# A change to a kernel

A Trainium2 kernel in raw Bass. Each change is traced through the code before it is run; then its result is given, and at the end why.

## The inputs

From the reference program:

~~~python
D_MODEL = 1024
BATCH = 1
SEQ = 128
DEPTH = 2
DEC_BATCH = 1
DEC_SEQ = 256
PAST_LEN = 128
GRID_W = 64
N_MIXERS = 2
N_MLSTM_LAYERS = (DEPTH + 1) // 2
N_ATTN_LAYERS = DEPTH // 2
EPS = 1e-6
M_HEADS = 4
M_DQK = D_MODEL // (2 * M_HEADS)
M_DV = D_MODEL // M_HEADS
M_CHUNK = 128
M_CONV_W = 3
M_QK_DIM = 2 * M_HEADS * M_DQK
M_V_DIM = M_HEADS * M_DV
M_IN_DIM = M_QK_DIM + M_V_DIM + M_V_DIM + 4 * M_HEADS
M_F_BIAS_LO = 3.0
M_F_BIAS_HI = 6.0
A_HEADS = 16
A_KV_HEADS = 4
A_HEAD_DIM = D_MODEL // A_HEADS
A_ROPE_AXIS = A_HEAD_DIM // 2
ROPE_THETA = 10000.0
Q_BLOCK = 128
A_QKV_DIM = (A_HEADS + 2 * A_KV_HEADS) * A_HEAD_DIM
P_HEADS = 8
P_NKEYS = 128
P_NEXPERTS = P_NKEYS * P_NKEYS
P_DKEY = 256
P_TOPK = 16
P_TOKEN_BLOCK = 128
kernel_name = 'hybrid_mlstm_gqa_peer_diffusion_step'
~~~

The reference program's inputs, by name, type and shape:

~~~text
x_prompt: float32 [1, 128, 1024]
x_sample: float32 [1, 256, 1024]
state_mlstm_C: float32 [1, 1, 2, 4, 128, 256]
state_mlstm_n: float32 [1, 1, 2, 4, 128]
state_mlstm_m: float32 [1, 1, 2, 4]
cache_attn_k: float32 [1, 1, 4, 128, 64]
cache_attn_v: float32 [1, 1, 4, 128, 64]
c: float32 [1, 1024]
c_ctx: float32 [1024]
ada_w: float32 [2, 1024, 6144]
ada_b: float32 [2, 6144]
norm_g: float32 [2, 2, 1024]
final_g: float32 [1024]
mlstm_w_in: float32 [1, 1024, 3088]
mlstm_conv_w: float32 [1, 3, 1024]
mlstm_conv_b: float32 [1, 1024]
mlstm_gate_b: float32 [1, 16]
mlstm_head_g: float32 [1, 1024]
mlstm_w_out: float32 [1, 1024, 1024]
attn_w_qkv: float32 [1, 1024, 1536]
attn_q_g: float32 [1, 64]
attn_k_g: float32 [1, 64]
attn_w_out: float32 [1, 1024, 1024]
peer_w_q: float32 [2, 1024, 2048]
peer_subkeys: float32 [2, 8, 2, 128, 128]
peer_u: float32 [2, 16384, 1024]
peer_v: float32 [2, 16384, 1024]
~~~

## The kernel

This version passes the check below. Parts that the changes do not touch are left out, as marked.

~~~python
import concourse.bass as bass
from concourse import mybir
from contextlib import ExitStack
import numpy as np
F32 = mybir.dt.float32
U32 = mybir.dt.uint32
ALU = mybir.AluOpType
ACT = mybir.ActivationFunctionType
AX = mybir.AxisListType
P = 128
D = 1024
KC = D // P
EPS = 1e-6
DEPTH = 2
MH, DQK, DV = 4, 128, 256
KSCALE = DQK ** -0.5
AH, AKV, HD = 16, 4, 64
ASCALE = HD ** -0.5
QKV = (AH + 2 * AKV) * HD
PH, NKEYS, TOPK = 8, 128, 16
# ... lines 21 to 23 left out
GS = 2
GROUPS = SLOTS // GS
QUARTERS = 4
QH = PH // QUARTERS
RING = 6
AHEAD = 7
WC = 256
WRING = 3
# ... lines 32 to 39 left out
BLOCKS = {"P": [0], "S": [1, 2]}
# ... lines 41 to 49 left out
def plan():
    def norm(l, w, g):
        for b in BLOCKS[g]:
            yield ("NORM", l, w, b)
            yield ("NT", l, w, b)
    def mlstm(g):
        nb = len(BLOCKS[g])
        yield from norm(0, 0, g)
        yield from (("MLQK", g, h) for h in range(2))
        for h in range(2):
# ... lines 60 to 73 stand in the diff
        nb = len(BLOCKS[g])
        yield from norm(1, 0, g)
# ... lines 76 to 78 left out
        yield from ((k, g, b, kv) for b in range(nb) for kv in range(AKV) for k in ("AS", "AP", "AV"))
        yield ("T2", 1, g)
        yield from (("OUT", 1, g, h) for h in range(2))
    def choice(l, g, b, quarters, queries):
        for q in quarters:
            if queries:
                yield ("PQ", l, g, q)
            yield from ((k, l, g, b, q) for k in ("PS", "PT", "PC", "PG"))
# ... lines 87 to 93 stand in the diff
        done = spent = 0
        chosen = QUARTERS - sum(s[0] == "PG" and (s[1], BLOCKS[s[2]][s[3]]) == (l, b) for s in steps)
        for s in steps:
            upto = min(int((GROUPS - 4) * spent / total), chosen * GROUPS // QUARTERS - AHEAD * (chosen < QUARTERS))
            if upto > done:
                yield ("GROUPS", l, b, done, upto)
                done = upto
            yield s
            spent += cost(s)
            chosen += s[0] == "PG" and (s[1], BLOCKS[s[2]][s[3]]) == (l, b)
# ... lines 104 to 119 stand in the diff
        if q == 2:
            yield from ((k, 0, "P", 0, 0) for k in ("PT", "PC", "PG"))
    first, others, every = range(1), range(1, QUARTERS), range(QUARTERS)
    later = list(mlstm("S"))
# ... lines 124 to 132 stand in the diff
    yield from spread(1, 1, [*choice(1, "S", 0, others, True), *choice(1, "S", 1, range(2), False), ("FG",), ("YOUT", 0)])
    yield from spread(1, 2, [*choice(1, "S", 1, range(2, QUARTERS), False), ("YOUT", 1)])
    yield ("YOUT", 2)
PLAN = list(plan())
# ... lines 137 to 143 stand in the diff
            order += [i + 1, i]
            i += 2
# ... lines 146 to 154 left out
def psum_tiles(s):
    k = s[0]
    nb = len(BLOCKS[s[1]]) if len(s) > 1 and s[1] in ("P", "S") else 0
    if k == "MOD":
        return "AADADADD"
    if k == "NT":
        return "AD"
    if k == "MLQK":
# ... lines 163 to 178 stand in the diff
        return "A" * (2 * len(BLOCKS[s[2]]) + 2)
    if k == "OUT":
        return "D" * (2 * len(BLOCKS[s[2]]))
    if k == "PQ":
        return "AAAA"
    if k == "PS":
        return "D" if s[4] else "DAA"
    if k == "AT":
        return "AAA"
    if k == "AS":
        return "AAAA"
    if k == "AP":
        return "DDDD"
    if k == "AV":
        return "D"
    if k in ("GATE", "FG"):
        return "AA"
    return ""
# ... lines 197 to 219 left out
def weight_loads(A):
    loads, turns, free_at, tiles = [], {}, {}, 0
    last_early = PLAN.index(("PS", 0, "P", 0, QUARTERS - 1))
    for i, s in enumerate(PLAN):
        for src, last in weight_tiles(s, A):
            n = len(loads)
            place = n % (WRING + RING * GS) if i <= last_early else n % WRING
            turns[place] = turns.get(place, 0) + 1
            loads.append((src, place, turns[place], free_at.get(place, 0)))
            free_at[place] = tiles + last + 1
# ... lines 230 to 239 stand in the diff
    def after(*kinds):
# ... lines 241 to 253 stand in the diff
    if s[0] == "AS" and who == "P":
# ... lines 255 to 264 left out
def trunk(nc, A, O):
    ctx = ExitStack()
    with ctx:
        def sb(name, shape, dt=F32):
            return ctx.enter_context(nc.sbuf_tensor(name, shape, dt))
        def sem(name):
            return ctx.enter_context(nc.semaphore(name))
# ... lines 272 to 274 left out
        xb = sb("xb", [P, 2, D])
        hT = sb("hT", [P, KC, 2 * P])
        small = sb("small", [P, NSMALL])
        diag = sb("diag", [P, RING * GS, P])
# ... lines 279 to 284 left out
        side = sb("side", [P, D])
# ... lines 286 to 290 left out
        arena = sb("arena", [P, ARENA])
# ... lines 292 to 294 left out
        ident, ones = cst("ident"), cst("ones")
        tri = cst("tri").rearrange("p (d n) -> p d n", d=2)
        mask = cst("mask").rearrange("p (d n) -> p d n", d=2)
# ... lines 298 to 313 left out
        raw, _ = area(at, KC, 2 * P + 2)
        hm, _ = area(at, 2, D)
        at += KC * (2 * P + 2)
        cv, at = area(at, KC, 2 * P)
        va, at = area(at, 2, MH, DV + 1)
        Cst, at = area(at, MH, DV + 1)
        W = xn[:, 0:512].rearrange("p (h n) -> p h n", n=P)
        WT = xn[:, 512:1024].rearrange("p (h n) -> p h n", n=P)
        Nn = sb("Nn", [P, MH, DV + 1])
        Nflat = Nn[:].rearrange("p a b -> p (a b)")
# ... lines 324 to 348 left out
        ig = cols(80, 16).rearrange("p (b d h) -> p b d h", b=2, d=2)
        nlf = cols(96, 16).rearrange("p (b d h) -> p b d h", b=2, d=2)
        bt = cols(112, 32).rearrange("p (b n) -> p b n", b=2)
        rcol = cols(144, 16).rearrange("p (b d h) -> p b d h", b=2, d=2)
        mst = cols(160, 8).rearrange("p (d h) -> p d h", d=2)
        rall, rmx, nMp = cols(168, 4), cols(172, 4), cols(176, 4)
        t12, ae = cols(180, 8), cols(188, 8)
# ... lines 356 to 361 stand in the diff
        gates_all = gtmp[:, 0].rearrange("p (b n) -> p b n", b=2)
        acc = ctx.enter_context(nc.psum_tensor("acc", [P, D], F32))
        banks = [ctx.enter_context(nc.psum_tensor(f"bank{i}", [P, 512], F32)) for i in range(BANKS)]
        inputs_in = sem("inputs_in")
        w_in = [sem(f"weights_in{i}") for i in range(WRING + RING * GS)]
        loads, last_use = weight_loads(A)
        rows_in = [sem(f"rows_in{i}") for i in range(RING * GS)]
        tile_full = sem("tile_full")
        act_freed, dve_freed = sem("act_emptied_tile"), sem("dve_emptied_tile")
        freed = {"A": act_freed, "D": dve_freed}
        act_step, dve_step = sem("act_step"), sem("dve_step")
        act_chain, dve_chain = sem("act_chain"), sem("dve_chain")
        zeroed = sem("zeroed")
# ... lines 375 to 380 stand in the diff
        dots, gelus, weighted, diags, summed = sem("dots"), sem("gelus"), sem("weighted"), sem("diags"), sem("summed")
        side_summed, side_zero = sem("side_summed"), sem("side_zero")
        sum_read, y_done, stored = sem("sum_read"), sem("y_done"), sem("stored")
# ... lines 384 to 394 stand in the diff
                total["acts"] += s[0] in ACT_ENDS
                total["dves"] += dve_ends(s)
            def begin(i):
# ... lines 398 to 407 stand in the diff
                return place["first"] + j + 1
            def by(j):
                return freed[owner[place["first"] + j][0]]
            def emptied(j):
                return owner[place["first"] + j][1]
            def next_of(sem, k=1):
                key = id(sem)
                seen[key] = seen.get(key, 0) + k
                return seen[key]
            def one():
                place["chain"] += 1
# ... lines 419 to 425 stand in the diff
            return slice(b * P, (b + 1) * P)
# ... lines 427 to 449 left out
        block = ctx.enter_context(nc.Block())
# ... lines 451 to 459 stand in the diff
        @block.gpsimd
        def _(pool):
            for n, (l, b) in enumerate(GORDER):
                for g in range(n * GROUPS, (n + 1) * GROUPS):
# ... lines 464 to 469 left out
                    for j in range(GS):
                        r = (g % RING) * GS + j
                        slot = (g - n * GROUPS) * GS + j
                        if g < RING:
                            pool.wait_ge(tile_full, last_use[WRING + r])
                        nc.gpsimd.indirect_dma_start(
                            out=rows[:, r, :], out_offset=None, in_=A["uv"],
                            in_offset=bass.IndirectOffsetOnAxis(ap=eidx[:, b, slot:slot + 1], axis=0))\
# ... lines 478 to 484 stand in the diff
                    pe.wait_ge(by(j - BANKS), emptied(j - BANKS))
                return tile(j)
            def mm(out, lhsT, rhs, start, stop):
                return nc.tensor.matmul(out, lhsT, rhs, start=start, stop=stop)
            def weights():
                _, place, turn, _ = loads[used[0]]
# ... lines 491 to 497 left out
            def transposes(out, ins):
                for i, a in enumerate(ins):
                    last = nc.tensor.transpose(out[:, i * P:(i + 1) * P], a, ident)
                return last
# ... lines 502 to 529 left out
            def group(order, n, slot, ring, turn, g):
                if g == 2 and n >= GROUPS:
                    pe.wait_ge(sum_read, n // GROUPS)
                if g is None or g >= 2:
                    add_up(order, n - 2, (ring - 2) % RING, g == 2)
# ... lines 535 to 541 stand in the diff
                tiles, by_act, by_dve, acts, dves = begin(n_entry)
                if by_act:
                    pe.wait_ge(act_freed, by_act)
# ... lines 545 to 578 left out
                elif k == "MLG":
                    nb = len(BLOCKS[s[1]])
                    t = open_tile(0)
# ... lines 582 to 589 stand in the diff
                        last = mm(t[:, b * 16 + 8:b * 16 + 16], ones, nlf[:, b].rearrange("p d h -> p (d h)"), True, True)
                    last.then_inc(tile_full, 1)
                elif k == "MLD":
# ... lines 593 to 606 stand in the diff
                    if g == "S" and b == d and k == "MLB":
                        pe.wait_ge(state_in, next_of(state_in, 32))
                    for i in range(2):
                        h = i + 2 * (k == "MLE")
                        if g == "S":
# ... lines 612 to 627 stand in the diff
                    for b in range(len(BLOCKS[g])):
# ... lines 629 to 683 left out
                elif k == "FG":
# ... lines 685 to 691 stand in the diff
            def copy_tile(j, out, n=512, view=None):
                act.wait_ge(tile_full, full(j))
                t = tile(j)[:, 0:n]
                f(out, view(t) if view else t, ACT.Copy).then_inc(act_freed, 1)
# ... lines 696 to 709 left out
            def last_groups(order, n):
                diagonals(order, n - 1, (n - 1) % RING)
# ... lines 712 to 718 stand in the diff
                tiles, by_act, by_dve, acts, dves = begin(n_entry)
# ... lines 720 to 737 left out
                elif k == "MOD":
                    for j in range(4):
                        act.wait_ge(tile_full, full(MOD_ROWS[j]))
# ... lines 741 to 746 stand in the diff
                    c = COND[b]
                    act.wait_ge(tile_full, full(0))
                    t = tile(0)
                    place = tok(b - (b > 0))
# ... lines 751 to 754 left out
                elif k == "MLQK":
                    _, g, half = s
# ... lines 757 to 759 left out
                elif k == "CONV":
                    _, g, half = s
# ... lines 762 to 767 left out
                elif k == "MLV":
                    _, g, half = s
                    nb = len(BLOCKS[g])
# ... lines 771 to 779 left out
                elif k == "MLD":
                    _, g, d, b = s
                    if g == "S" and b == d:
                        act.dma_start(Cst[:, :, 0:DV], A["state_mlstm_C"][0, 0, d].rearrange("h p v -> p h v"))\
                            .then_inc(state_in, 16)
# ... lines 785 to 797 stand in the diff
                        for i in range(2):
                            h = i + 2 * (k == "MLE")
                            act.wait_ge(tile_full, full(2 * i))
                            t = tile(2 * i)
                            f(Nn[:, h, :], t[:, 0:DV + 1], ACT.Copy, scale=ae[:, h:h + 1]).then_inc(act_freed, 1)
# ... lines 803 to 815 stand in the diff
                    for b in range(len(BLOCKS[s[1]])):
                        act.wait_ge(mean_sq, next_of(mean_sq))
                        f(sd[:, 0:MH], ms[:, 0:MH], ACT.Sqrt).then_inc(root, 1)
                elif k == "MLO":
                    nb = len(BLOCKS[s[1]])
# ... lines 821 to 827 stand in the diff
                    for b in range(nb):
                        for i in range(2):
                            act.wait_ge(tile_full, full(2 * b + i))
# ... lines 831 to 879 left out
                    copy_tile(2, kTa[:, :, tok(b + (g == "S"))], 512, lambda t: t.rearrange("p (v n) -> p v n", n=P))
# ... lines 881 to 895 left out
                elif k == "YOUT":
                    b = s[1]
                    rsqrt_parts(x[:, b, :])
                    act.wait_ge(y_done, next_of(y_done))
                    store(O["y_prompt"][0] if b == 0 else O["y_sample"][0, tok(b - 1), :], x[:, b, :])
            act.wait_ge(stored, 16 * sent["stored"])
# ... lines 902 to 908 stand in the diff
            def rsqrt(n, width):
                V.tensor_scalar(ms[:, 0:n], ssq[:, 0:n], 1.0 / width, EPS, ALU.mult, ALU.add).then_inc(mean_sq, 1)
                dve.wait_ge(root, next_of(root))
# ... lines 912 to 957 left out
            def last_groups(b):
                def body(order, n):
                    weigh(b, n - 1, SLOTS - GS, (n - 1) % RING)
                    if has_side(order, (n - 1) % RING):
# ... lines 962 to 968 stand in the diff
                tiles, by_act, by_dve, acts, dves = begin(n_entry)
# ... lines 970 to 1034 left out
                elif k == "MLG":
                    g = s[1]
                    nb = len(BLOCKS[g])
# ... lines 1038 to 1044 left out
                    kinds = gtmp[:, 0, 0:16 * nb].rearrange("p (e k h) -> p e k h", k=2, h=MH)
# ... lines 1046 to 1052 left out
                    dve.wait_ge(soft_gate, next_of(soft_gate))
                    V.tensor_tensor(flat[1], flat[1], part[3], ALU.add).then_inc(log_gate, 1)
                    if g == "P":
# ... lines 1056 to 1096 stand in the diff
                        h = i + 2 * (k == "MLE")
                        if g == "S":
                            dve.wait_ge(by(2 * i), emptied(2 * i))
                            dve.wait_ge(tile_full, full(2 * i + 1))
# ... lines 1101 to 1108 left out
                    dve.wait_ge(by(3 if g == "S" else 1), emptied(3 if g == "S" else 1))
                    V.tensor_scalar(den, Nn[:, :, DV], -1.0, None, ALU.mult).then_inc(dve_chain, one())
# ... lines 1111 to 1117 stand in the diff
                    out = hm[:, b, :].rearrange("p (h v) -> p h v", v=DV)
                    if d == 0:
                        V.tensor_tensor(out, Nn[:, :, 0:DV], bc(rden, DV), ALU.mult).then_inc(dve_step, 1)
                    else:
                        V.tensor_tensor(Nn[:, :, 0:DV], Nn[:, :, 0:DV], bc(rden, DV), ALU.mult).then_inc(dve_chain, one())
                        dve.wait_ge(dve_chain, noted())
# ... lines 1124 to 1160 stand in the diff
                        dve.wait_ge(dve_chain, noted())
                        V.tensor_reduce(ssq[:, 0:MH], Nn[:, :, 0:DV], AX.X, ALU.add).then_inc(dve_chain, one())
                        dve.wait_ge(dve_chain, noted())
                        rsqrt(MH, DV)
                        last = V.tensor_tensor(h4, h4, bc(rstd[:, 0:MH], DV), ALU.mult)
                        if b < len(BLOCKS[s[1]]) - 1:
# ... lines 1167 to 1181 stand in the diff
                    nb = len(BLOCKS[g])
                    if l == 1 and g == "P" and half == 0:
# ... lines 1184 to 1196 left out
                                last.then_inc(dve_chain, one())
# ... lines 1198 to 1203 stand in the diff
                    q = s[4]
# ... lines 1205 to 1357 left out
_OUTS = [("y_prompt", (1, 128, 1024)), ("y_sample", (1, 256, 1024)), ("new_C", (1, 1, 2, 4, 128, 256)),
# ... lines 1359 to 1366 left out
    half = HD // 4
# ... lines 1368 to 1389 left out
    layers, _, n = w.shape
# ... lines 1391 to 1405 left out
    keys = v["peer_subkeys"].reshape(DEPTH, QUARTERS, 2 * QH * NKEYS, P)
# ... lines 1407 to 1409 left out
    A = {n: nc.dram_tensor(f"in_{n}", a.shape, mybir.dt.from_np(a.dtype), kind="ExternalInput").ap() for n, a in arrays.items()}
    O = {n: nc.dram_tensor(f"out_{n}", shape, F32, kind="ExternalOutput").ap() for n, shape in _OUTS}
# ... lines 1412 to 1414 left out
~~~

## The check

Each version is built for the chip and then run in the instruction-level simulator with its race detector on. The run must end, and the outputs must be finite and agree with the reference within bounds. A version can fail by a data race, a semaphore race, a deadlock, NaN or inf, wrong values, a read of memory that it has not written, or a refusal by the build. The simulator fills memory that was never written with NaN and refuses most reads of bytes that still belong to an earlier tile.

## Change 1, to the kernel above

~~~diff
--- before.py
+++ after.py
@@ -60,14 +60,15 @@
             yield ("CONV", g, h)
             yield ("MLV", g, h)
         yield ("MLG", g)
+        yield ("MLH", g)
         for d in range(2):
             order = list(range(nb))[::1 - 2 * d]
             for n, b in enumerate(order):
                 yield from ((k, g, d, b) for k in ("MLD", "MLW", "MLA", "MLB", "MLE"))
-                if g == "P" or n < nb - 1:
+                if n < nb - 1:
                     yield from ((k, g, d, b) for k in ("MLC", "MLK", "MLU"))
         yield ("MLN", g)
-        yield from (("MLO", g, h) for h in range(2))
+        yield from ((k, g, h) for h in range(2) for k in ("MLO", "MLM"))
         yield ("T2", 0, g)
         yield from (("OUT", 0, g, h) for h in range(2))
     def attention(g):
@@ -87,7 +88,7 @@
     def cost(s):
         both = "S" in s
         return {"MLQK": 13, "MLV": 13, "MLO": 13, "OUT": 13, "PQ": 13, "AQKV": 13, "AS": 4, "AP": 5, "AV": 5, "MOD": 10}.get(s[0], 0) / (2 - both) \
-            or {"MLD": 4, "MLW": 4, "MLA": 4, "MLB": 4, "MLE": 5, "MLC": 3, "MLK": 2, "MLU": 5, "MLG": 8, "MLN": 10, "PS": 4, "PC": 5, "PG": 7, "PT": 5, "AN": 15, "CONV": 6, "NT": 4}.get(s[0], 6)
+            or {"MLD": 4, "MLW": 4, "MLA": 4, "MLB": 4, "MLE": 5, "MLC": 3, "MLK": 2, "MLU": 5, "MLG": 5, "MLH": 4, "MLM": 3, "MLN": 10, "PS": 4, "PC": 5, "PG": 7, "PT": 5, "AN": 15, "CONV": 6, "NT": 4}.get(s[0], 6)
     def spread(l, b, steps):
         steps = list(steps)
         total = sum(cost(s) for s in steps)
@@ -104,16 +105,19 @@
         yield ("GATE", l, b)
         yield ("GROUPS", l, b, done, GROUPS)
         yield ("FIN", l, b)
-    def between(steps, extra):
-        for s in steps:
-            if s in extra:
-                yield extra[s]
-            yield s
+    def cell(kinds, d):
+        return [(k, "P", d, 0) for k in kinds]
     yield ("INIT",)
+    yield ("NORM", 0, 0, 0)
     yield from (("MOD", 0, q) for q in range(2))
-    yield from between(mlstm("P"), {("MLB", "P", 0, 0): ("MOD", 0, 2), ("MLC", "P", 0, 0): ("MOD", 0, 3),
-                                    ("MLB", "P", 1, 0): ("MOD", 0, 4), ("MLC", "P", 1, 0): ("MOD", 0, 5)})
-    yield from between(norm(0, 1, "P"), {("NT", 0, 1, 0): ("MOD", 1, 0)})
+    yield from (("NT", 0, 0, 0), ("MLG", "P"), ("MLQK", "P", 0), ("MLH", "P"), ("MLQK", "P", 1))
+    yield from (("CONV", "P", 0), ("MLV", "P", 0), ("CONV", "P", 1))
+    yield from (*cell(["MLD"], 0), *cell(["MLD"], 1), ("MLV", "P", 1), *cell(["MLW"], 0), *cell(["MLW"], 1))
+    yield from (*cell(["MLA"], 0), *cell(["MLA"], 1), ("MLO", "P", 0), *cell(["MLB", "MLE"], 0), *cell(["MLB", "MLE"], 1))
+    yield from (("MOD", 0, 2), ("MLO", "P", 1), ("MLN", "P"), ("MLM", "P", 0), ("MLM", "P", 1), ("T2", 0, "P"), ("MOD", 0, 3))
+    yield from (*cell(["MLC"], 0), *cell(["MLC"], 1), *cell(["MLK"], 0), *cell(["MLK"], 1))
+    yield from (("OUT", 0, "P", 0), *cell(["MLU"], 0), ("OUT", 0, "P", 1), *cell(["MLU"], 1))
+    yield from (("NORM", 0, 1, 0), ("MOD", 0, 4), ("NT", 0, 1, 0))
     for q in range(QUARTERS):
         yield ("PQ", 0, "P", q)
         yield ("PS", 0, "P", 0, q)
@@ -124,9 +128,9 @@
     quarter = {q: [(k, 0, "P", 0, q) for k in ("PT", "PC", "PG")] for q in others}
     start = [*quarter[1], *later[0:4], *quarter[2], later[4], *quarter[3], later[5], later[6]]
     later = [s for s in later if s not in start]
-    yield from spread(0, 0, [*start, *later, *norm(0, 1, "S"), *choice(0, "S", 0, first, True)])
+    yield from spread(0, 0, [*start, *later, ("MOD", 0, 5), *norm(0, 1, "S"), *choice(0, "S", 0, first, True)])
     yield from spread(0, 1, [*choice(0, "S", 0, others, True), *choice(0, "S", 1, every, False),
-                             *(("MOD", 1, q) for q in range(1, 6))])
+                             *(("MOD", 1, q) for q in range(6))])
     yield from spread(0, 2, [*attention("P"), *norm(1, 1, "P"), *choice(1, "P", 0, every, True)])
     yield ("CACHE",)
     yield from spread(1, 0, [*attention("S"), *norm(1, 1, "S"), *choice(1, "S", 0, first, True)])
@@ -137,7 +141,7 @@
 FIRST_SCORES = ("PS", 0, "P", 0, 0)
 def in_order(who):
     late = {"P": (), "A": ("NT", "MLQK", "MLV", "MLO", "AQKV", "PQ", "OUT", "T2", "PS", "MLB", "MLE", "AS"),
-            "D": ("NT", "MLQK", "MLV", "MLO", "AQKV", "PQ", "OUT", "T2", "PS", "MLB", "MLE", "MLU", "MOD", "AS", "AP", "AV")}[who]
+            "D": ("NT", "MLQK", "MLV", "MLO", "MLM", "AQKV", "PQ", "OUT", "T2", "PS", "MLB", "MLE", "MLU", "MOD", "AS", "AP", "AV")}[who]
     order, i = [], 0
     while i < len(PLAN):
         if PLAN[i][0] in late and PLAN[i + 1][0] == "GROUPS":
@@ -163,16 +167,14 @@
         return "AAAA"
     if k in ("MLV", "MLO", "AQKV"):
         return "A" * (2 * nb)
-    if k == "MLG":
-        return "DD"
-    if k == "MLD":
-        return "DD"
+    if k in ("MLG", "MLH", "MLD"):
+        return "D"
+    if k in ("MLW", "MLC"):
+        return "" if s[1:3] == ("P", 1) else "D"
     if k == "MLA":
         return "A"
     if k in ("MLB", "MLE"):
         return "AD" * 2 if s[1] == "S" else "D" * 2
-    if k == "MLC":
-        return "D"
     if k == "MLU":
         return "D" * MH
     if k == "T2":
@@ -230,10 +232,10 @@
         tiles += len(psum_tiles(s))
     return loads, free_at
 ACT_ENDS = ("INIT", "CONV")
-IDLE = {"P": ("INIT", "MLW", "MLK", "NORM", "CONV", "MLN", "PT", "PC", "PG", "AN", "FIN", "YOUT", "CACHE"), "A": ("MLK", "PT", "PC", "OUT", "FIN", "AP", "AV"),
-        "D": ("INIT", "MLQK", "PQ", "AQKV", "T2", "CACHE", "GATE", "FG")}
+IDLE = {"P": ("INIT", "MLK", "NORM", "CONV", "MLN", "MLM", "PT", "PC", "PG", "AN", "FIN", "YOUT", "CACHE"), "A": ("MLH", "MLK", "MLM", "PT", "PC", "OUT", "FIN", "AP", "AV"),
+        "D": ("INIT", "MLQK", "MLO", "PQ", "AQKV", "T2", "CACHE", "GATE", "FG")}
 def dve_ends(s):
-    return s[0] in ("MLV", "MLG", "MLE", "MLN", "MLO", "OUT", "PT", "PC", "PG", "AN", "FIN", "YOUT", "NORM") \
+    return s[0] in ("MLV", "MLH", "MLE", "MLN", "MLM", "OUT", "PT", "PC", "PG", "AN", "FIN", "YOUT", "NORM") \
         or (s[0] == "MOD" and s[2] in (1, 4))
 def needed(i, who):
     s = PLAN[i]
@@ -241,13 +243,33 @@
         return max(j for j in range(i) if PLAN[j][0] in kinds) + 1
     if s in [(k, *FIRST_SCORES[1:]) for k in ("PT", "PC", "PG")]:
         return PLAN.index(FIRST_SCORES) + 1
-    if s[0] in ("MLQK", "MLV", "MLG", "PQ", "AQKV"):
+    if s[0] == "MLN" and who == "D":
+        return after("MLE")
+    if s[0] in ("MLQK", "MLV", "MLG", "MLH", "MLW", "MLC", "MLN", "PQ", "AQKV") and not (s[0] in ("MLW", "MLC") and who == "P"):
         return after("NT")
+    if s[0] in ("MLW", "MLA", "MLC", "MLU") and who == "P":
+        return after("CONV")
+    if s[0] in ("MLB", "MLE") and who == "P":
+        return PLAN.index(("MLA", *s[1:])) + 1
+    if s[0] == "CONV" and who == "D":
+        return PLAN.index(("MLQK", *s[1:])) + 1
+    if s[0] == "MLD" and who == "P" or s[0] == "MLA" or s[0] == "CONV" and who == "A":
+        return after("NT")
+    if s == ("MLB", "P", 1, 0) and who == "D":
+        return PLAN.index(("MLE", "P", 0, 0)) + 1
+    if s[0] in ("MLD", "MLB", "MLE", "MLK", "MLU", "MLO") and s[1] == "P":
+        return after("NT")
+    if s[0] == "MLM":
+        return max(PLAN.index(("MLO", *s[1:])), PLAN.index(("MLN", s[1]))) + 1
+    if s[0] == "T2" and s[1] == 0 and who != "D":
+        return PLAN.index(("MLM", s[2], 1)) + 1
+    if s[0] == "NT" and who == "P":
+        return PLAN.index(("NORM", *s[1:])) + 1
     if s[0] == "MOD":
         return after("INIT")
     if s[0] == "MLO" and who == "P":
         return after("NT")
-    if s[0] == "OUT" and who == "P":
+    if s[0] == "OUT":
         return after("T2")
     if s[0] == "PS" and who != "D":
         return after("PQ")
@@ -356,6 +378,16 @@
         dww, dw = cols(196, 8), cols(204, 8)
         den, rden = cols(212, 4), cols(216, 4)
         mpp = cols(220, 4)
+        def cell(g, d):
+            if (g, d) != ("P", 1):
+                return (W, WT, Cst, rall, nMp, t12, ae, dww, dw)
+            second = [side[:, 8 * i:8 * i + n] for i, n in enumerate((4, 4, 8, 8, 8, 8))]
+            return (hm[:, 1, 0:512].rearrange("p (h n) -> p h n", n=P), hm[:, 1, 512:1024].rearrange("p (h n) -> p h n", n=P),
+                    va[:, 1], *second)
+        def weighed_keys(g, d):
+            return diag[:].rearrange("p a b -> p (a b)")[:, 512 * d:512 * d + 512].rearrange("p (h n) -> p h n", n=P) if g == "P" else W
+        def shared(g, d):
+            return 0 if g == "P" else d
         smx, nsmx, rsum, rrs = cols(224, 4), cols(228, 4), cols(232, 4), cols(236, 4)
         gsum, grec = cols(224, 2 * QH), cols(224 + 2 * QH, QH)
         gtmp = xn[:, 0:128].rearrange("p (a n) -> p a n", a=4)
@@ -375,6 +407,8 @@
         squares, mean_sq, root = sem("squares"), sem("mean_sq"), sem("root")
         convolved, abs_gate, soft_gate, log_gate = sem("convolved"), sem("abs_gate"), sem("soft_gate"), sem("log_gate")
         decay_rows, maxima, probs_raw = sem("decay_rows"), sem("maxima"), sem("probs_raw")
+        prompt_in, sample_in = sem("prompt_in"), sem("sample_in")
+        probs_done, keys_weighed = sem("probs_done"), sem("keys_weighed")
         carry_in, carry_exp, state_in, state_out = sem("carry_in"), sem("carry_exp"), sem("state_in"), sem("state_out")
         key_pairs, cache_in, row_max, kv_done = sem("key_pairs"), sem("cache_in"), sem("row_max"), sem("kv_done")
         tops, top_exp, experts_chosen = sem("tops"), sem("top_exp"), sem("experts_chosen")
@@ -384,11 +418,12 @@
         def places(who):
             owner, seen = [], {}
             place = {"first": 0, "chain": 0}
-            before = []
+            before, held = [], 0
             total = {"A": 0, "D": 0, "acts": 0, "dves": 0}
             for s in PLAN:
-                held = {"MLW": 2, "MLA": 1, "MLK": 1}.get(s[0], 0)
                 before.append((len(owner), total["A"], total["D"] - held, total["acts"], total["dves"]))
+                shared = len(s) > 2 and s[1:3] == ("P", 0)
+                held += {"MLD": 1, "MLW": len(psum_tiles(s)) - 1, "MLA": shared - 1, "MLC": len(psum_tiles(s)), "MLK": shared - 1}.get(s[0], 0)
                 for e in psum_tiles(s):
                     total[e] += 1
                     owner.append((e, total[e]))
@@ -398,10 +433,13 @@
                 place["first"] = before[i][0]
                 s = PLAN[i]
                 if s[0] in (*IDLE[who], "GROUPS") or (s[0] == "PS" and who == "A" and s[4]) \
-                        or (s[0] == "MLU" and who == "A" and s[1] == "S"):
+                        or (s[0] == "MLU" and who == "A" and s[1] == "S") \
+                        or (s[0] in ("MLD", "MLB", "MLE") and who == "A" and s[1] == "P"):
                     return 0, 0, 0, 0, 0
                 counts = before[needed(i, who)]
                 return (0, counts[1], 0, 0, 0) if s[0] == "PS" and who == "P" else counts
+            def of(step):
+                return before[PLAN.index(step)][0] - place["first"]
             def tile(j):
                 return banks[(place["first"] + j) % BANKS]
             def full(j):
@@ -419,7 +457,7 @@
                 return 1
             def noted():
                 return place["chain"]
-            return begin, tile, full, by, emptied, next_of, one, noted
+            return begin, of, tile, full, by, emptied, next_of, one, noted
         def weight_place(i):
             return wt[:, i, :] if i < WRING else rows[:, i - WRING, :]
         def tok(b):
@@ -451,9 +489,11 @@
         @block.sync
         def _(sp):
             sp.dma_start(small[:], A["small"]).then_inc(inputs_in, 16)
-            sp.dma_start(x[:, 0, :], A["x_prompt"][0]).then_inc(inputs_in, 16)
-            sp.dma_start(x[:, 1:3, :], A["x_sample"][0].rearrange("(b p) n -> p b n", p=P)).then_inc(inputs_in, 16)
-            for src, place, turn, free in loads:
+            for n, (src, place, turn, free) in enumerate(loads):
+                if n == 2:
+                    sp.dma_start(x[:, 0, :], A["x_prompt"][0]).then_inc(prompt_in, 16)
+                if n == WRING + RING * GS:
+                    sp.dma_start(x[:, 1:3, :], A["x_sample"][0].rearrange("(b p) n -> p b n", p=P)).then_inc(sample_in, 16)
                 if free:
                     sp.wait_ge(tile_full, free)
                 sp.dma_start(weight_place(place)[:, 0:src.shape[1]], src).then_inc(w_in[place], 16)
@@ -478,7 +518,7 @@
                             .then_inc(rows_in[r], 16)
         @block.tensor
         def _(pe):
-            begin, tile, full, by, emptied, next_of, one, noted = places("P")
+            begin, of, tile, full, by, emptied, next_of, one, noted = places("P")
             used = [0]
             def open_tile(j):
                 if full(j) > BANKS:
@@ -535,7 +575,7 @@
             def last_groups(order, n):
                 add_up(order, n - 2, (n - 2) % RING, False)
                 add_up(order, n - 1, (n - 1) % RING, False)
-            pe.wait_ge(inputs_in, 48)
+            pe.wait_ge(inputs_in, 16)
             for n_entry in in_order("P"):
                 s = PLAN[n_entry]
                 k = s[0]
@@ -582,8 +622,10 @@
                     for b in range(nb):
                         last = product(t[:, b * 16:b * 16 + 16], lambda q: hT[:, q, tok(b)], lambda q: w_gate[:, q, :])
                     last.then_inc(tile_full, 1)
+                elif k == "MLH":
+                    nb = len(BLOCKS[s[1]])
                     pe.wait_ge(log_gate, next_of(log_gate))
-                    t = open_tile(1)
+                    t = open_tile(0)
                     for b in range(nb):
                         for d in range(2):
                             mm(t[:, b * 16 + d * 4:b * 16 + d * 4 + 4], tri[:, d, :], nlf[:, b, d, :], True, True)
@@ -593,14 +635,22 @@
                     _, g, d, b = s
                     pe.wait_ge(decay_rows, next_of(decay_rows))
                     t = open_tile(0)
-                    mm(t[:], ones, W.rearrange("p h n -> p (h n)"), True, True).then_inc(tile_full, 1)
-                    t = open_tile(1)
-                    for h in range(MH):
-                        last = mm(t[:, h * P:(h + 1) * P], cv[:, h, tok(b)], cv[:, 4 + h, tok(b)], True, True)
-                    last.then_inc(tile_full, 1)
+                    mm(t[:], ones, cell(g, d)[0].rearrange("p h n -> p (h n)"), True, True).then_inc(tile_full, 1)
+                elif k == "MLW":
+                    _, g, d, b = s
+                    if d == shared(g, d):
+                        t = open_tile(0)
+                        for h in range(MH):
+                            last = mm(t[:, h * P:(h + 1) * P], cv[:, h, tok(b)], cv[:, 4 + h, tok(b)], True, True)
+                        last.then_inc(tile_full, 1)
                 elif k == "MLA":
-                    pe.wait_ge(by(-1), emptied(-1))
-                    transposes(open_tile(0), [W[:, h, :] for h in range(MH)]).then_inc(tile_full, 1)
+                    _, g, d, b = s
+                    if (g, d) == ("P", 0):
+                        pe.wait_ge(probs_done, 1)
+                    else:
+                        scores = of(("MLW", g, shared(g, d), b))
+                        pe.wait_ge(by(scores), emptied(scores))
+                    transposes(open_tile(0), [cell(g, d)[0][:, h, :] for h in range(MH)]).then_inc(tile_full, 1)
                 elif k in ("MLB", "MLE"):
                     _, g, d, b = s
                     per = 2 if g == "S" else 1
@@ -612,16 +662,21 @@
                             t = open_tile(per * i)
                             mm(t[:, 0:DV + 1], cv[:, h, tok(b)], Cst[:, h, :], True, True).then_inc(tile_full, 1)
                         t = open_tile(per * i + per - 1)
-                        mm(t[:, 0:DV + 1], WT[:, h, :], va[:, b, h, :], True, True).then_inc(tile_full, 1)
+                        mm(t[:, 0:DV + 1], cell(g, d)[1][:, h, :], va[:, b, h, :], True, True).then_inc(tile_full, 1)
                 elif k == "MLC":
                     _, g, d, b = s
-                    transposes(open_tile(0), [cv[:, 4 + h, tok(b)] for h in range(MH)]).then_inc(tile_full, 1)
+                    if d == shared(g, d):
+                        transposes(open_tile(0), [cv[:, 4 + h, tok(b)] for h in range(MH)]).then_inc(tile_full, 1)
                 elif k == "MLU":
                     _, g, d, b = s
-                    pe.wait_ge(by(-1), emptied(-1))
+                    if (g, d) == ("P", 0):
+                        pe.wait_ge(keys_weighed, 1)
+                    else:
+                        keys = of(("MLC", g, shared(g, d), b))
+                        pe.wait_ge(by(keys), emptied(keys))
                     for h in range(MH):
                         t = open_tile(h)
-                        mm(t[:, 0:DV + 1], W[:, h, :], va[:, b, h, :], True, True).then_inc(tile_full, 1)
+                        mm(t[:, 0:DV + 1], weighed_keys(g, d)[:, h, :], va[:, b, h, :], True, True).then_inc(tile_full, 1)
                 elif k == "T2":
                     _, l, g = s
                     src = hm if l == 0 else qkv
@@ -685,7 +740,7 @@
                     on_all_partitions(0, lambda q: cst("final_g")[:, q:q + 1])
         @block.scalar
         def _(act):
-            begin, tile, full, by, emptied, next_of, one, noted = places("A")
+            begin, of, tile, full, by, emptied, next_of, one, noted = places("A")
             sent = {"stored": 0, "state_out": 0}
             def f(out, in_, func, **kw):
                 return nc.scalar.activation(out, in_, func, **kw)
@@ -712,7 +767,7 @@
             def store(out, in_):
                 act.dma_start(out, in_).then_inc(stored, 16)
                 sent["stored"] += 1
-            act.wait_ge(inputs_in, 48)
+            act.wait_ge(inputs_in, 16)
             for n_entry in in_order("A"):
                 s = PLAN[n_entry]
                 k = s[0]
@@ -741,6 +796,10 @@
                         t = tile(MOD_ROWS[j])
                         f(mod_rows[:, j % 2, :], t[:, 0:WC], ACT.Copy).then_inc(act_freed, 1)
                 elif k == "NORM":
+                    if s == ("NORM", 0, 0, 0):
+                        act.wait_ge(prompt_in, 16)
+                    if s == ("NORM", 0, 0, 1):
+                        act.wait_ge(sample_in, 16)
                     rsqrt_parts(x[:, s[3], :], normed(s))
                 elif k == "NT":
                     _, l, w, b = s
@@ -785,13 +844,14 @@
                         act.dma_start(Cst[:, :, DV], A["state_mlstm_n"][0, 0, d].rearrange("h p -> p h"), allow_slow_non_contiguous=True)\
                             .then_inc(state_in, 16)
                 elif k == "MLW":
+                    W_, _, _, _, nMp_, t12_, ae_, _, _ = cell(*s[1:3])
                     act.wait_ge(maxima, next_of(maxima))
-                    f(ae, t12, ACT.Exp).then_inc(act_chain, one())
+                    f(ae_, t12_, ACT.Exp).then_inc(act_chain, one())
                     for h in range(MH):
-                        last = f(W[:, h, :], W[:, h, :], ACT.Exp, bias=nMp[:, h:h + 1])
+                        last = f(W_[:, h, :], W_[:, h, :], ACT.Exp, bias=nMp_[:, h:h + 1])
                     last.then_inc(probs_raw, 1)
                 elif k == "MLA":
-                    copy_tile(0, WT.rearrange("p h n -> p (h n)"))
+                    copy_tile(0, cell(*s[1:3])[1].rearrange("p h n -> p (h n)"))
                 elif k in ("MLB", "MLE"):
                     if s[1] == "S":
                         act.wait_ge(act_chain, noted())
@@ -803,13 +863,13 @@
                 elif k == "MLC":
                     _, g, d, b = s
                     act.wait_ge(carry_in, next_of(carry_in))
-                    f(dw, dww, ACT.Exp).then_inc(carry_exp, 1)
+                    f(cell(g, d)[8], cell(g, d)[7], ACT.Exp).then_inc(carry_exp, 1)
                 elif k == "MLU":
                     _, g, d, b = s
                     if g == "P":
                         act.wait_ge(by(MH - 1), emptied(MH - 1))
-                        act.dma_start(O["new_C"][0, 0, d].rearrange("h p v -> p h v"), Cst[:, :, 0:DV]).then_inc(state_out, 16)
-                        act.dma_start(O["new_n"][0, 0, d].rearrange("h p -> p h"), Cst[:, :, DV], allow_slow_non_contiguous=True).then_inc(state_out, 16)
+                        act.dma_start(O["new_C"][0, 0, d].rearrange("h p v -> p h v"), cell(g, d)[2][:, :, 0:DV]).then_inc(state_out, 16)
+                        act.dma_start(O["new_n"][0, 0, d].rearrange("h p -> p h"), cell(g, d)[2][:, :, DV], allow_slow_non_contiguous=True).then_inc(state_out, 16)
                         act.dma_start(O["new_m"][0, 0, d:d + 1, :], mst[0:1, d, :]).then_inc(state_out, 16)
                         sent["state_out"] += 3
                 elif k == "MLN":
@@ -821,7 +881,8 @@
                     for i in range(2 * nb):
                         act.wait_ge(tile_full, full(i))
                         t = tile(i)
-                        f(Nflat[:, i * WC:(i + 1) * WC], t[:, 0:WC], ACT.Sigmoid).then_inc(act_freed, 1)
+                        out = Nflat[:, i * WC:(i + 1) * WC] if s[1] == "S" else xb[:, 1, (2 * s[2] + i) * WC:(2 * s[2] + i + 1) * WC]
+                        f(out, t[:, 0:WC], ACT.Sigmoid).then_inc(act_freed, 1)
                 elif k == "T2":
                     _, l, g = s
                     nb = len(BLOCKS[g])
@@ -902,7 +963,7 @@
             act.wait_ge(state_out, 16 * sent["state_out"])
         @block.vector
         def _(dve):
-            begin, tile, full, by, emptied, next_of, one, noted = places("D")
+            begin, of, tile, full, by, emptied, next_of, one, noted = places("D")
             V = nc.vector
             def bc(ap, n):
                 return ap.unsqueeze(len(ap.shape)).to_broadcast([*ap.shape, n])
@@ -962,7 +1023,7 @@
                         add_up(n - 1, (n - 1) % RING)
                 return body
             V.memset(cs[:], 0.0).then_inc(zeroed, 1)
-            dve.wait_ge(inputs_in, 48)
+            dve.wait_ge(inputs_in, 16)
             for n_entry in in_order("D"):
                 s = PLAN[n_entry]
                 k = s[0]
@@ -1056,41 +1117,49 @@
                         V.memset(mst, 0.0).then_inc(dve_chain, one())
                     else:
                         V.tensor_copy(mst.rearrange("p d h -> p (d h)"), cst("m0")).then_inc(dve_chain, one())
-                    dve.wait_ge(tile_full, full(1))
-                    t = tile(1)
+                elif k == "MLH":
+                    nb = len(BLOCKS[s[1]])
+                    dve.wait_ge(tile_full, full(0))
+                    t = tile(0)
                     V.tensor_copy(bt[:, 0:nb, :], t[:, 0:16 * nb].rearrange("p (b n) -> p b n", n=16)).then_inc(dve_freed, 1)
-                    dve.wait_ge(by(1), emptied(1))
+                    dve.wait_ge(by(0), emptied(0))
                     V.tensor_tensor(rcol[:, 0:nb].rearrange("p b d h -> p b (d h)"), ig[:, 0:nb].rearrange("p b d h -> p b (d h)"),
                                         bt[:, 0:nb, 0:8], ALU.add).then_inc(dve_step, 1)
                 elif k == "MLD":
                     _, g, d, b = s
                     each = lambda m: m.unsqueeze(1).to_broadcast([P, MH, P])
-                    V.tensor_tensor(WT, each(tri[:, d, :]), bc(nlf[:, b, d, :], P), ALU.mult).then_inc(dve_chain, one())
-                    V.tensor_tensor(W, each(ident), bc(ig[:, b, d, :], P), ALU.mult).then_inc(dve_chain, one())
-                    dve.wait_ge(dve_chain, noted())
-                    V.tensor_tensor(W, W, WT, ALU.add).then_inc(decay_rows, 1)
+                    W_, WT_ = cell(g, d)[0:2]
+                    V.tensor_tensor(WT_, each(tri[:, d, :]), bc(nlf[:, b, d, :], P), ALU.mult).then_inc(dve_chain, one())
+                    V.tensor_tensor(W_, each(ident), bc(ig[:, b, d, :], P), ALU.mult).then_inc(dve_chain, one())
+                    dve.wait_ge(dve_chain, noted())
+                    V.tensor_tensor(W_, W_, WT_, ALU.add).then_inc(decay_rows, 1)
                 elif k == "MLW":
                     _, g, d, b = s
                     each = lambda m: m.unsqueeze(1).to_broadcast([P, MH, P])
-                    dve.wait_ge(tile_full, full(-2))
-                    t = tile(-2).rearrange("p (h n) -> p h n", n=P)
-                    V.tensor_reduce(rall, t, AX.X, ALU.max).then_inc(dve_chain, one())
-                    V.tensor_tensor(W, t, each(mask[:, d, :]), ALU.add).then_inc(dve_freed, 1)
-                    dve.wait_ge(by(-2), emptied(-2))
-                    V.tensor_reduce(rmx, W, AX.X, ALU.max).then_inc(dve_chain, one())
+                    W_, _, _, rall_, nMp_, t12_, _, _, _ = cell(g, d)
+                    sums = of(("MLD", *s[1:]))
+                    dve.wait_ge(tile_full, full(sums))
+                    t = tile(sums).rearrange("p (h n) -> p h n", n=P)
+                    V.tensor_reduce(rall_, t, AX.X, ALU.max).then_inc(dve_chain, one())
+                    V.tensor_tensor(W_, t, each(mask[:, d, :]), ALU.add).then_inc(dve_freed, 1)
+                    dve.wait_ge(by(sums), emptied(sums))
+                    V.tensor_reduce(rmx, W_, AX.X, ALU.max).then_inc(dve_chain, one())
                     dve.wait_ge(dve_chain, noted())
                     V.tensor_tensor(rmx, rmx, mst[:, d, :], ALU.max).then_inc(dve_chain, one())
                     dve.wait_ge(dve_chain, noted())
-                    V.tensor_tensor(t12[:, 0:4], mst[:, d, :], rmx, ALU.subtract).then_inc(dve_chain, one())
-                    V.tensor_scalar(nMp, rmx, -1.0, None, ALU.mult).then_inc(dve_chain, one())
-                    dve.wait_ge(dve_chain, noted())
-                    V.tensor_tensor(t12[:, 4:8], bt[:, b, 4 * d:4 * d + 4], nMp, ALU.add).then_inc(maxima, 1)
+                    V.tensor_tensor(t12_[:, 0:4], mst[:, d, :], rmx, ALU.subtract).then_inc(dve_chain, one())
+                    V.tensor_scalar(nMp_, rmx, -1.0, None, ALU.mult).then_inc(dve_chain, one())
+                    dve.wait_ge(dve_chain, noted())
+                    V.tensor_tensor(t12_[:, 4:8], bt[:, b, 4 * d:4 * d + 4], nMp_, ALU.add).then_inc(maxima, 1)
                 elif k == "MLA":
-                    dve.wait_ge(tile_full, full(-1))
-                    t = tile(-1)
+                    _, g, d, b = s
+                    scores = of(("MLW", g, shared(g, d), b))
+                    dve.wait_ge(tile_full, full(scores))
+                    t = tile(scores)
                     dve.wait_ge(probs_raw, next_of(probs_raw))
-                    Wf = W.rearrange("p h n -> p (h n)")
-                    V.scalar_tensor_tensor(Wf, t[:], KSCALE, Wf, ALU.mult, ALU.mult).then_inc(dve_freed, 1)
+                    Wf = cell(g, d)[0].rearrange("p h n -> p (h n)")
+                    V.scalar_tensor_tensor(Wf, t[:], KSCALE, Wf, ALU.mult, ALU.mult)\
+                        .then_inc(probs_done if (g, d) == ("P", 0) else dve_freed, 1)
                 elif k in ("MLB", "MLE"):
                     _, g, d, b = s
                     for i in range(2):
@@ -1111,7 +1180,7 @@
                     dve.wait_ge(dve_chain, noted())
                     V.tensor_tensor(den, den, Nn[:, :, DV], ALU.max).then_inc(dve_chain, one())
                     dve.wait_ge(dve_chain, noted())
-                    V.tensor_tensor(den, den, ae[:, 4:8], ALU.max).then_inc(dve_chain, one())
+                    V.tensor_tensor(den, den, cell(g, d)[6][:, 4:8], ALU.max).then_inc(dve_chain, one())
                     dve.wait_ge(dve_chain, noted())
                     V.reciprocal(rden, den).then_inc(dve_chain, one())
                     dve.wait_ge(dve_chain, noted())
@@ -1124,37 +1193,36 @@
                         V.tensor_tensor(out, out, Nn[:, :, 0:DV], ALU.add).then_inc(dve_step, 1)
                 elif k == "MLC":
                     _, g, d, b = s
-                    V.tensor_tensor(mpp, mst[:, d, :], rall, ALU.max).then_inc(dve_chain, one())
-                    dve.wait_ge(dve_chain, noted())
-                    V.tensor_tensor(dww[:, 0:4], mst[:, d, :], mpp, ALU.subtract).then_inc(dve_chain, one())
-                    dve.wait_ge(dve_chain, noted())
-                    V.tensor_tensor(dww[:, 4:8], rcol[:, b, d, :], mpp, ALU.subtract).then_inc(carry_in, 1)
+                    rall_, dww_ = cell(g, d)[3], cell(g, d)[7]
+                    V.tensor_tensor(mpp, mst[:, d, :], rall_, ALU.max).then_inc(dve_chain, one())
+                    dve.wait_ge(dve_chain, noted())
+                    V.tensor_tensor(dww_[:, 0:4], mst[:, d, :], mpp, ALU.subtract).then_inc(dve_chain, one())
+                    dve.wait_ge(dve_chain, noted())
+                    V.tensor_tensor(dww_[:, 4:8], rcol[:, b, d, :], mpp, ALU.subtract).then_inc(carry_in, 1)
                     V.tensor_tensor(mst[:, d, :], mpp, bt[:, b, 8 + 4 * d:12 + 4 * d], ALU.subtract).then_inc(dve_chain, one())
                     dve.wait_ge(dve_chain, noted())
                 elif k == "MLK":
                     _, g, d, b = s
+                    dw_ = cell(g, d)[8]
                     dve.wait_ge(carry_exp, next_of(carry_exp))
-                    V.tensor_scalar(dw[:, 4:8], dw[:, 4:8], KSCALE, None, ALU.mult).then_inc(dve_chain, one())
-                    dve.wait_ge(dve_chain, noted())
-                    dve.wait_ge(tile_full, full(-1))
-                    t = tile(-1)
-                    V.tensor_tensor(W, t[:].rearrange("p (h n) -> p h n", n=P), bc(dw[:, 4:8], P), ALU.mult).then_inc(dve_freed, 1)
+                    V.tensor_scalar(dw_[:, 4:8], dw_[:, 4:8], KSCALE, None, ALU.mult).then_inc(dve_chain, one())
+                    dve.wait_ge(dve_chain, noted())
+                    keys = of(("MLC", g, shared(g, d), b))
+                    dve.wait_ge(tile_full, full(keys))
+                    V.tensor_tensor(weighed_keys(g, d), tile(keys)[:].rearrange("p (h n) -> p h n", n=P), bc(dw_[:, 4:8], P), ALU.mult)\
+                        .then_inc(keys_weighed if (g, d) == ("P", 0) else dve_freed, 1)
                 elif k == "MLU":
                     _, g, d, b = s
-                    if g == "P" and d == 1:
-                        dve.wait_ge(state_out, 48)
                     for h in range(MH):
                         dve.wait_ge(tile_full, full(h))
                         t = tile(h)
                         if g == "P":
-                            last = V.tensor_copy(Cst[:, h, :], t[:, 0:DV + 1])
+                            last = V.tensor_copy(cell(g, d)[2][:, h, :], t[:, 0:DV + 1])
                         else:
                             last = V.scalar_tensor_tensor(Cst[:, h, :], Cst[:, h, :], dw[:, h:h + 1], t[:, 0:DV + 1],
                                                           ALU.mult, ALU.add)
                         last.then_inc(dve_freed, 1)
                 elif k == "MLN":
-                    if s[1] == "P":
-                        dve.wait_ge(state_out, 96)
                     for b in range(len(BLOCKS[s[1]])):
                         h4 = hm[:, b, :].rearrange("p (h v) -> p h v", v=DV)
                         V.tensor_tensor(Nn[:, :, 0:DV], h4, h4, ALU.mult).then_inc(dve_chain, one())
@@ -1167,15 +1235,14 @@
                             last.then_inc(dve_chain, one())
                             dve.wait_ge(dve_chain, noted())
                     last.then_inc(dve_step, 1)
-                elif k == "MLO":
+                elif k == "MLM":
                     _, g, half = s
                     nb = len(BLOCKS[g])
-                    for j in range(2):
-                        for b in range(nb):
-                            i = j * nb + b
-                            dve.wait_ge(by(i), emptied(i))
-                            h1 = hm[:, b, (2 * half + j) * DV:(2 * half + j + 1) * DV]
-                            last = V.tensor_tensor(h1, h1, Nflat[:, i * WC:(i + 1) * WC], ALU.mult)
+                    for b in range(nb):
+                        h2 = hm[:, b, 2 * half * DV:(2 * half + 2) * DV].rearrange("p (j v) -> p j v", v=DV)
+                        o = Nflat[:, 0:2 * nb * WC].rearrange("p (j b n) -> p j b n", b=nb, n=WC)[:, :, b, :] if g == "S" \
+                            else xb[:, 1, 2 * half * DV:(2 * half + 2) * DV].rearrange("p (j v) -> p j v", v=DV)
+                        last = V.tensor_tensor(h2, h2, o, ALU.mult)
                     last.then_inc(dve_step, 1)
                 elif k == "OUT":
                     _, l, g, half = s
@@ -1198,6 +1265,8 @@
                     last.then_inc(dve_step, 1)
                 elif k == "PS":
                     n = slice(2 * QH * s[4], 2 * QH * (s[4] + 1))
+                    if s == FIRST_SCORES:
+                        dve.wait_ge(state_out, 96)
                     dve.wait_ge(tile_full, full(0))
                     V.tensor_copy(sc[:, n, :], tile(0)[:].rearrange("p (e n) -> p e n", n=NKEYS)).then_inc(dve_freed, 1)
                 elif k == "PT":
~~~

### Trace

1. Hunks in order.
 - `plan`: adds MLH and MLM, hand-orders the prompt mLSTM with both directions interleaved, moves MOD steps, drops MLC/MLK/MLU only from the generic prompt path.
 - `cost`, `in_order`: MLM joins the late list of D.
 - `psum_tiles`: MLG, MLH and MLD one D tile each; MLW and MLC one, none for ("P", 1).
 - `IDLE`, `dve_ends`, `needed`: new step names and weaker waits.
 - New views: `cell` (second set in `hm[:, 1]`, `va[:, 1]`, `side`), `weighed_keys` in `diag`, `shared`.
 - Semaphores `prompt_in`, `sample_in`, `probs_done`, `keys_weighed`; `held` becomes a running count; `of` is added.
 - Sync: x loads sit among the weights. PE, ACT and DVE bodies follow; the `state_out` waits move to `FIRST_SCORES`.

2. Tile numbers. With `acc` on two banks, at most six remain for `banks`. MOD 0 and 1 take 0-15, NT 16-17, MLG 18, MLQK0 19-22, MLH 23, MLQK1 24-27, MLV0 28-29, MLD0 30, MLD1 31, MLV1 32-33, MLW0 34, MLA0 35, MLA1 36, MLO0 37-38, MLB0 39-40 (taking four MLQK tiles). Can the D count be out of step with the order of frees? DVE frees 30 in MLW0, 31 in MLW1, 34 in MLA1, since MLA0 increments `probs_done` instead. That is allocation order, so `emptied` names the right increment.

3. `held`: MLD0 and MLD1 give 2; MLW0 adds 0 (frees 30, opens 34); MLW1 adds -1, leaving 1; MLA0 adds 0; MLA1 adds -1, leaving 0. MLC0 +1, MLC1 0, MLK0 0, MLK1 -1. For the sample: +1, 0, -1, +1, -1. No D tile is opened while the last one is held, so `total["D"] - held` counts exactly the earlier frees.

4. Can the pipeline lock? PE MLB0 opens tile 40 and needs 34 empty. That needs DVE MLA1, which needs the second `probs_raw` from ACT MLW1. ACT reaches MLW1 after MLV1, which needs only PE tiles 32-33. PE MLA0 waits `probs_done` 1, from DVE MLA0. No edge leads back to a later PE step. MLC's tile K is freed in MLK1; MLU0's last tile is K+6, after OUT0's two, and MLK1 precedes OUT0 on DVE. No cycle.

5. Second cell against `raw`. `raw` and `hm` start at the same `at`; `hm[:, 1]` covers floats 1024-2047, which are `raw` rows near q=4..7. MLD ("P", 1) on DVE writes there while its `needed` is only `after("NT")`. Does CONV still read? `needed` makes DVE CONV wait for `("MLQK", *s[1:])`, and ACT CONV only for NT plus `convolved`, which fits DVE as the reader of `raw`. DVE MLD ("P", 0) waits `dve_chain` on its own multiplies, issued after CONV's reads, before MLD ("P", 1) writes, and ACT's `raw` writes were awaited by CONV. The CONV bodies are left out; no printed line shows ACT reading `raw`.

6. W and WT of cell 0 lie in `xn`, as do `gtmp` and the normalised tokens. DVE MLG and MLD wait `after("NT")`, which counts NT's emptied tiles, so PE has finished reading. `log_gate` reaches PE MLH, and DVE MLH waits that tile before `bt`; MLD reads `nlf` later still.

7. PE MLB/MLE wait up to and including MLA of the same step: WT copied, `va` from MLV1 earlier on ACT, and for the sample `Cst` from the prior MLU, which precedes MLA. DVE MLE reads `ae` after PE's tile, which followed ACT's copy, issued after the Exp. MLB ("P", 1) on DVE waits for MLE ("P", 0), covering `hm[:, 0]` before the add. MLN waits `after("MLE")`.

8. Sample reuse with weak waits. ACT MLA writes WT after `full(0)`, so earlier PE reads of WT are past. ACT MLW rewrites `ae` after `maxima`, later on DVE than MLE's read. ACT MLC rewrites `dw` after `carry_in`, later than MLU. DVE MLD and MLK for the sample meet no new branch, and the tail of `needed` is not printed.

9. MLO/MLM. The prompt puts sigmoids in `xb[:, 1, (2*half+i)*256]`; MLM reads the same 512 columns per half. The sample writes `Nflat` at i=j*2+b and the view "(j b n)" takes j stride 512, b stride 256: equal; 1024 of 1028 floats. MLM waits for the later of MLO and MLN. Sample MLO1 on ACT matches no new branch that weakens it for S, and MLM0 ends with `dve_step`. T2 waits MLM 1, so `hT` is overwritten only after MLO's matmuls and `hm` is complete.

10. OUT on DVE now waits `after("T2")`. MOD 0 2 precedes T2, so the gate is in the count. The two halves use separate columns of `x`; the middle of the body is left out.

11. State output. Prompt MLU0 writes `Cst`, MLU1 writes `va[:, 1]`, each [P, 4, 257]. ACT waits for `emptied(MH - 1)` then issues three DMAs per direction: 6*16 = 96. DVE waits 96 at the first PS, before MLG S rewrites `mst` and before sample MLV or state loads (NT S comes after that PS, whose D free is counted). Only the total is awaited, so partial increments do not mislead. Does ACT PQ for quarter 0 write over `Cst` or `va` earlier? Its target and the arena layout are left out; printed lines show no overlap.

12. `diag`: 1536 floats, keys use 1024; PE MLU finishes before `GROUPS` can use it, as ACT waited for MLU's tiles. `side` slices reach float 48 and serve before any group. `keys_weighed` and `probs_done` each get one increment and one wait of 1.

13. Inputs: `inputs_in` has one DMA, waits of 16. `x[:, 0]` is read first in ACT NORM after `prompt_in`, sample blocks after `sample_in`; DVE follows through `squares`. x_sample is issued at load 15 before that load's wait. MOD 0 4 precedes NT 0 1 0, MOD 0 5 precedes FIN 0, and all of MOD 1 precedes layer 1.

14. `in_order`: DVE does GROUPS before MLM, ACT before MLO; GROUPS depends on neither, so no cycle forms.

15. Every suspicion followed closes on printed lines, apart from the unseen arena layout, CONV body, tail of `needed` and middle of the OUT body. The riskiest new access is MLD ("P", 1) writing `hm[:, 1]` over `raw`, closed by the `dve_chain` wait in MLD ("P", 0) behind CONV and CONV's wait for MLQK; second is the moved `state_out` wait, closed by `dve.wait_ge(state_out, 96)` at `FIRST_SCORES`. The forecast is a pass, with a data race as the remaining danger.

Verdict before the run: it passes the check (chance of passing: 75 in 100).

### Result

The version passed the check. It also gave the right result on a Trainium2 chip.

## Why change 1 passed

A near version failed with a data race:

~~~text
RaceCondition: Single-core race (core 0)
READ(arena) without proper synchronization with prior op WRITE(arena) which is DVE instruction #106, but this READ is only synchronized with DVE instructions through #105.
Prior Instruction I-12812 : DVE TensorTensor wait:S[dve_chain]>=51 out=[dt.float32@arena_set+1024:[[8220, 128], [1, 1024]]] in=[dt.float32@arena_set+1024:[[8220, 128], [1, 1024]], dt.float32@st_set+60:[[240, 128], [1, 4], [0, 256]]] op=AluOpType.mult  update:S[dve_step]++1
[cut]
~~~

From that version to this one:

~~~diff
--- before.py
+++ after.py
@@ -244,4 +244,6 @@
     if s in [(k, *FIRST_SCORES[1:]) for k in ("PT", "PC", "PG")]:
         return PLAN.index(FIRST_SCORES) + 1
+    if s[0] == "MLN" and who == "D":
+        return after("MLE")
     if s[0] in ("MLQK", "MLV", "MLG", "MLH", "MLW", "MLC", "MLN", "PQ", "AQKV") and not (s[0] in ("MLW", "MLC") and who == "P"):
         return after("NT")
@@ -259,5 +261,5 @@
         return after("NT")
     if s[0] == "MLM":
-        return PLAN.index(("MLO", *s[1:])) + 1
+        return max(PLAN.index(("MLO", *s[1:])), PLAN.index(("MLN", s[1]))) + 1
     if s[0] == "T2" and s[1] == 0 and who != "D":
         return PLAN.index(("MLM", s[2], 1)) + 1
~~~

In the prompt order, `("MLN", "P")` runs after both MLO steps and just before `("MLM", "P", 0)`. MLM multiplies `hm` in place on DVE. MLN's last write to `hm`, `V.tensor_tensor(h4, h4, bc(rstd[:, 0:MH], DV), ALU.mult)`, signals only through `dve_step`. MLM's entry counts must therefore cover MLN. The line `return max(PLAN.index(("MLO", *s[1:])), PLAN.index(("MLN", s[1]))) + 1` does that.

The near version stopped at `PLAN.index(("MLO", *s[1:])) + 1`, so for the prompt MLM's `dve_step` count left MLN out. Its message fits: the prior write is a DVE TensorTensor multiply, 1024 elements, in place in `arena`, with a 4-by-256 broadcast operand and `update:S[dve_step]++1`. That is MLN's last instruction, #106, while the reader is synchronised only through #105. The message cuts off the reader; it is likely MLM on DVE.

The deciding rule is in the Trainium skill's VectorE page: the DRAIN does not make a same-engine read-after-write safe, and a semaphore does. The message enforces the same. Here the code's `needed` supplies that wait. The passing version also ran correctly on the chip; no chip run of the near version is shown.

The trace in hindsight. The forecast was right. Step 9 decided it: "MLM waits for the later of MLO and MLN". Step 7's `after("MLE")` for MLN is the other line of the repair; it guards MLN's read of `hm` after MLE, which the message does not report.

Step 3 is false: "No D tile is opened while the last one is held". Tile 31 opens while 30 is held, and 34 while 31 is; the count stays exact because `held` is a running count of the tiles opened and not yet freed. Step 5 is false: "`raw` rows near q=4..7". Rows are 258 floats, so float 1024 lies in row 3 (774 to 1031).

Step 15 ranked `hm[:, 1]` over `raw` as riskiest, while the near run broke at MLN to MLM. Steps 5, 8, 10 and 11 rested partly on left-out lines; the pass settles the doubts about the CONV body and arena layout for the simulated run.

To carry over. When a step is split or reordered so that a same-engine VectorE consumer follows a different producer, check that its wait count covers the latest writer of every operand, not only the step that used to come last.
